# A change to a kernel

A Trainium2 kernel in raw Bass. Each change is traced through the code before it is run; then its result is given, and at the end why.

## The inputs

From the reference program:

~~~python
D_MODEL = 1024
BATCH = 1
SEQ = 256
DEPTH = 1
EPS = 1e-6
D_FF = 2816
MLA_HEADS = 8
MLA_Q_RANK = 384
MLA_KV_RANK = 256
MLA_NOPE = 64
MLA_ROPE = 32
MLA_V = 64
MLA_THETA = 10000.0
MLA_WIDTH = MLA_HEADS * MLA_V
DIL_HEADS = 8
DIL_HEAD_DIM = 64
DIL_PATTERNS = ((128, 1), (512, 4), (2048, 16))
DIL_WIDTH = DIL_HEADS * DIL_HEAD_DIM
ROPE_THETA = 500000.0
ROPE_DIM = DIL_HEAD_DIM // 4
N_BRANCH = 2
Q_BLOCK = 128
NEG = -1e30
IN_SPLITS = (MLA_Q_RANK, MLA_KV_RANK, MLA_ROPE, DIL_WIDTH, DIL_WIDTH, DIL_WIDTH, N_BRANCH * D_MODEL)
IN_DIM = int(sum(IN_SPLITS))
GRID_W = 64
CTX_LEN = 256
CONV_W = 3
M_HEADS = 4
M_HEAD_DIM = 128
M_WIDTH = M_HEADS * M_HEAD_DIM
M_CHUNK = 64
A_HEADS = 4
A_SUB_DIM = 64
A_V_DIM = 2 * A_SUB_DIM
A_WIDTH = A_HEADS * A_V_DIM
ROPE_BASE = 10000.0
ROPE_FREQS = A_SUB_DIM // 4
S_HEADS = 8
S_HEAD_DIM = 64
S_WIDTH = S_HEADS * S_HEAD_DIM
S_GROUPS = 2
S_STATE = 128
S_CHUNK = 64
S_CONV_DIM = S_WIDTH + 2 * S_GROUPS * S_STATE
N_BRANCH_2 = 3
def setup_inputs(seed=0):
    out = dict(first_inputs(seed))
    for name, value in second_inputs(seed + 1).items():
        if name != "x":
            out[name + "_2"] = value
    return out
def setup_inputs(seed=0):
    import zlib
    import numpy as np
    out = dict(_drawn_inputs(seed))
    spreads = {}
    factors = {'ffn2_post_g': 3.69,
     'b_mod_2': 3.35,
     'norm1_g_2': 6.407,
     'norm2_g_2': 5.452,
     'm_conv_w_2': 3.408,
     'm_conv_b_2': 200.0,
     'm_igate_b_2': 200.0,
     'm_fgate_b_2': 2.906,
     'm_norm_g_2': 21.651,
     'a_qnorm_g_2': 8.0,
     'a_knorm_g_2': 8.0,
     'a_lambda_2': 8.0,
     'a_subln_g_2': 22.159,
     's_conv_b_2': 25.104,
     's_d_2': 200.0,
     's_norm_g_2': 8.0}
    for name, (base, spread) in spreads.items():
        noise = np.random.default_rng([zlib.crc32(name.encode()), seed]).standard_normal(out[name].shape)
        drawn = base * np.exp(spread * noise) if base else spread * noise
        out[name] = __import__('jax').numpy.asarray(drawn.astype(out[name].dtype))
    for name, factor in factors.items():
        out[name] = (out[name] * factor).astype(out[name].dtype)
    return out
~~~

## The kernel

This version passes the check below. Parts that the changes do not touch are left out, as marked.

~~~python
from contextlib import ExitStack
import numpy as np
import concourse.bass as bass
from concourse import mybir
F32 = mybir.dt.float32
F32R = mybir.dt.float32r
I32 = mybir.dt.int32
ALU = mybir.AluOpType
ACT = mybir.ActivationFunctionType
AX_X = mybir.AxisListType.X
P = 128
T = 256
TT = 2 * T
D = 1024
DC = D // P
# ... lines 16 to 90 left out
def table_constants():
# ... lines 92 to 113 left out
    inv = (np.float32(10000.0) ** (-np.arange(freqs, dtype=np.float32) / freqs)).astype(np.float32)
# ... lines 115 to 117 left out
    ang = place[(p % 64) // 32][:, :] * inv[p % 16][:, None]
# ... lines 119 to 155 left out
MEM, END_COMMON = regions([
    ("ring", RING * TILE), ("h", DC * T), ("u", DC * TT), ("vec", NVEC), ("cst", NCST),
    ("hidden", 2 * T), ("silu", 2 * T), ("root", T), ("inv", T), ("ones", P), ("small", 448), ("modc", 96),
# ... lines 159 to 179 left out
NORM_COLUMNS = COND_SUMS_CTX + 2 * TILE
# ... lines 181 to 242 left out
def two_blocks(nc, dram):
    with ExitStack() as ctx:
        start = -(-nc.sbuf_base // 32) * 32
        low = ctx.enter_context(nc.sbuf_tensor("low", [P, SPLIT_AT], F32))
        high = ctx.enter_context(nc.sbuf_tensor("high", [P, END_ALL - SPLIT_AT], F32))
# ... lines 248 to 250 left out
        def S(name):
            if name not in sems:
                sems[name] = ctx.enter_context(nc.semaphore(name))
            return sems[name]
# ... lines 255 to 297 left out
        inv = view(MEM, "inv")
# ... lines 299 to 301 left out
        half_gain = place(NORM_COLUMNS + 66, 48)
# ... lines 303 to 306 left out
        tmp = place(MEM["scratch"][0] + 2048, 2048).rearrange("p (a b) -> p a b", a=DC)
# ... lines 308 to 332 left out
        acc = [half_bank(n // 2, n % 2) for n in range(DC)]
        out_acc = acc[:7] + [half_bank(5, 0)]
# ... lines 335 to 345 left out
        merged2 = tmp
# ... lines 347 to 423 left out
        def _(pe):
# ... lines 425 to 483 left out
                pe.wait_ge(S("squares"), SQ_BASE[name] + n)
            def square_sum_ready(name, sem, n):
                if NORM_AT[name]:
                    pe.wait_ge(S("inv_copied"), NORM_AT[name])
                pe.wait_ge(S(sem), n)
            def spread(name):
                i = NORM_AT[name]
                pe.wait_ge(S("inverses"), i + 1)
                for j in range(2):
                    mm = pe.matmul(psum[:, SUMS, T + j * P:T + (j + 1) * P],
                                   inverses[:, 2 * i + j:2 * i + j + 1].broadcast_to([P, P]), ident, start=True, stop=True)
                mm.then_inc(S("spread"), 1)
            def ffn(k):
                base = FC * k
                def gate_up(par, t, more=0, hid=None):
                    if hid is not None:
                        pe.wait_ge(S("hidden_ready"), hid)
                    for a in range(2):
                        w = split_tile(k, t + a, more)
                        if k < 2 and a == 1 and isinstance(more, int) and t == 2:
                            spread(f"ffn{k + 1}_pre")
                        for c_ in range(DC):
                            if k == 0 and isinstance(more, int) and t == 0:
                                pe.wait_ge(S("input_split"), c_ + 1)
                            mm = split_product(half_bank(PJ[par], a), w, slice(c_ * P, (c_ + 1) * P),
                                               (u_hi[:, c_, :], u_lo[:, c_, :]),
                                               c_ == 0, c_ == DC - 1)
                            if k < 2 and a == 0 and c_ == 3 and isinstance(more, int) and t == 2:
                                square_sum_ready(f"ffn{k + 1}_pre", "square_sums", (1, 4)[k])
                                add_squares(f"ffn{k + 1}_pre", sq[:, 0, :], True, True)
                        mm.then_inc(S("tiles_used"), 1)
                def gate_up_first():
                    for c_ in range(DC):
                        pe.wait_ge(S("input_split"), DC * k + c_ + 1)
                        for a in range(2):
                            mm = split_product(half_bank(PJ[0], a), split_tile(k, a), slice(c_ * P, (c_ + 1) * P),
                                               (u_hi[:, c_, :], u_lo[:, c_, :]), c_ == 0 and a == 0, c_ == DC - 1,
                                               skip_group_check=True)
                            if c_ == DC - 1:
                                mm.then_inc(S("tiles_used"), 1)
                def down(par, t, hid, first, last, more=0):
                    w = split_tile(k, t, more)
                    pe.wait_ge(S("hidden_split"), hid)
                    for n in range(DC):
                        mm = split_product(acc[n], w, slice(n * P, (n + 1) * P),
                                           (hidden_hi[:, par, :], hidden_lo[:, par, :]),
                                           first and n % 2 == 0, last, skip_group_check=True)
                        if last and n in (1, 3, 5):
                            mm.then_inc(S("down_pairs"), 1)
                    mm.then_inc(S("tiles_used"), 1)
                if k:
                    gate_up_first()
# ... lines 536 to 542 stand in the diff
                if k == 1:
                    pe.wait_ge(S("post_scaled"), 16)
                if k == 2:
                    pe.wait_ge(S("added"), 8)
                down(0, 4, base + 1, True, False)
                gate_up(0, 5, hid=base + 1)
                down(1, 7, base + 2, False, False)
                gate_up(1, 8, hid=base + 2)
                with pe.Fori(1, FC // 2 - 1) as i:
                    down(0, 4, i * 2 + (base + 1), False, False, i)
                    gate_up(0, 5, i, i * 2 + (base + 1))
                    down(1, 7, i * 2 + (base + 2), False, False, i)
                    gate_up(1, 8, i, i * 2 + (base + 2))
                down(0, 3 * FC - 2, base + FC - 1, False, False)
                down(1, 3 * FC - 1, base + FC, False, True)
            def modulation(k, who, first, last):
                if first == 0:
                    pe.wait_ge(S("cond_steps"), COND_DONE[k])
                for n in range(first, last):
                    g, i = n // DC, n % DC
                    col = 2 * (24 * k + n) + who
                    mm = pe.matmul(psum[:, MOD, col:col + 1], (cond_sums_ctx if who else cond_sums)[g][:, i * P:(i + 1) * P],
                                   ones[:, 0:1], start=True, stop=True)
                if last == (16 if who else 24):
                    mm.then_inc(S("cond_products"), 1)
            def wide(name, toks, lhs, banks):
                for kk in range(4):
                    w = tile_wait(AT[(name, kk)])
                    for n in range(toks):
                        for j in range(2):
                            mm = pe.matmul(psum[:, banks[n], :], lhs(2 * kk + j, n), w[:, j * 512:(j + 1) * 512],
                                           start=kk + j == 0, stop=kk + j == 4)
                    mm.then_inc(S("tiles_used"), 1)
            pe.wait_ge(S("ones_ready"), 1)
            pe.wait_ge(S("ident_loaded"), 16)
            ffn(0)
            pe.wait_ge(S("tables_loaded"), 48)
            add_eps("ffn1_post", "ffn1_pre", 1)
            for n in range(DC):
                squares_ready("ffn1_post", n // 2 + 1)
                add_squares("ffn1_post", sq[:, n, :], False, n == DC - 1)
            spread("ffn1_post")
            modulation(0, 0, 0, 24)
            u1k = lambda k: u1[:, k, :]
            def project(name, out=None, rhs=u1k, **kw):
                bank_free(pe, name)
                cols(tile_of(name), bank(name)[:, 0:T] if out is None else out, rhs, **kw)
            def split_project(name, out=None, hi=lambda k: p1_hi[:, k, :], lo=lambda k: p1_lo[:, k, :], **kw):
                bank_free(pe, name)
                split_cols(tile_of(name), bank(name)[:, 0:T] if out is None else out, hi, lo, **kw)
            for n in range(3):
                split_project(f"cq{n}", chunk_ready=lambda k: pe.wait_ge(S("input_parts"), INPUT_PARTS["mix_pre"] + k + 1))
# ... lines 595 to 726 left out
            for n in range(8):
                split_cols(AT[("out1", n)], out_acc[n], lambda k: p1_hi[:, k, :], lambda k: p1_lo[:, k, :],
                           lambda k: pe.wait_ge(S("input_parts"), INPUT_PARTS["merged1"] + k + 1))
                if n == 2:
                    square_sum_ready("ctx", "square_sums_2", 1)
                    add_squares("ctx", tmp[:, 0, :], True, True)
# ... lines 733 to 896 left out
            def space_sums():
                pe.wait_ge(S("branch_squares"), 2)
                for f in range(4):
                    mm = pe.matmul(psum[:, 6, f // 2 * T:(f // 2 + 1) * T], ones, tmp[:, f, :],
# ... lines 901 to 1029 left out
            def out_chunks(n, first, last, start):
                w = split_weights(AT[("out2", n)])
                for k in range(first, last):
                    pe.wait_ge(S("input_parts"), INPUT_PARTS["merged2"] + k + 1)
                    mm = split_product(out_acc[n], w, slice(k * P, (k + 1) * P), (p1_hi[:, k, :], p1_lo[:, k, :]),
# ... lines 1035 to 1052 left out
        def _(act):
# ... lines 1054 to 1058 left out
            def square_pair(k, src, scale=1.0, to=sq):
                act.activation(to[:, 2 * k:2 * k + 2, :], src, ACT.Square, scale=scale).then_inc(S("squares"), 1)
            def square_chunk(n, src, scale=1.0, to=sq):
                act.activation(to[:, n, :], src, ACT.Square, scale=scale).then_inc(S("squares"), 1)
# ... lines 1063 to 1155 left out
            def copy_bank(name, dst, src=None, func=ACT.Copy, **kw):
                product_ready(act, name)
                act.activation(dst, bank(name)[:, 0:T] if src is None else src, func, **kw).then_inc(read_done(name), 1)
# ... lines 1159 to 1183 left out
            copy_inverse("ffn1_pre", inv)
# ... lines 1185 to 1201 left out
            copy_inverse("ffn1_post", inv)
            for n in range(DC):
                act.wait_ge(S("residual"), n + 1)
# ... lines 1205 to 1235 left out
            copy_inverse("q_norm", inv)
# ... lines 1237 to 1264 left out
            def exps(k):
# ... lines 1266 to 1269 left out
                for j in range(2):
                    src = sbias[:, k % 2, j, :] if k < 8 else psum[:, k % 2, j * T:(j + 1) * T]
                    act.activation(prob[:, k % 2, j, :], src, ACT.Exp, bias=negmax[:, x + j:x + j + 1],
# ... lines 1273 to 1282 left out
            for k in range(16):
                evacuated(act, f"g1_{k}")
                act.activation(gates[:, k, :], rt[:, k % 2 * T:(k % 2 + 1) * T], ACT.Tanh, scale=0.5,
                               bias=bhalf[:, k:k + 1]).then_inc(S("g1_done"), 1)
                if k < 14:
                    weight_upper(AT[("g1", k + 2)])
                if k < 15:
                    exps(k + 1)
                turned(k)
                if k in (5, 7, 9, 11):
                    act.wait_ge(S("ctx_loaded"), 16)
                    i = (k - 5) // 2
                    square_pair(i, ctx_raw[:, 2 * i:2 * i + 2, :], to=tmp)
            merged_upper(merged1, "merged1", {4: [AT[("out1", 0)]], 5: [AT[("out1", 1)]]})
            act.preload_act_table(ACT.Sqrt)
            for n in range(2, 8):
                weight_upper(AT[("out1", n)])
                if n % 2:
                    act.wait_ge(S("tiles_used"), AT[("out1", n - 2)] + 1)
                    square_chunk(n - 3, out_acc[n - 3], 0.5)
                    square_chunk(n - 2, out_acc[n - 2], 0.5)
                if n == 5:
                    take_root("ctx", D)
            copy_inverse("ctx", inv_mix)
            uppers(1, 0, 3)
            act.wait_ge(S("tiles_used"), AT[("out1", 6)] + 1)
            square_chunk(6, out_acc[6], 0.5)
            uppers(1, 3, 4)
            act.wait_ge(S("tiles_used"), AT[("out1", 7)] + 1)
            square_chunk(7, out_acc[7], 0.5)
            take_root("mix_post", D)
            copy_inverse("mix_post", inv)
            for n in range(DC):
                act.wait_ge(S("residual"), 8 + n + 1)
                input_upper(1, n, "ffn2_pre")
                if n % 2:
                    square_pair(n // 2, h[:, n - 1:n + 1, :])
            take_root("ffn2_pre", D)
            uppers(1, 4, RING)
            act.preload_act_table(ACT.Silu)
            copy_inverse("ffn2_pre", inv)
            def shift_ctx(i):
                act.wait_ge(S("prescaled"), i + 1)
                act.activation(p2_hi_ctx[:, bass.ds(i, 1), :], u2[:, bass.ds(i, 1), 0:T], ACT.Identity,
                               bias=modc[:, bass.ds(i, 1), 1:2]).then_inc(S("input_uppers"), 1)
            def tail_2(par):
                if par:
                    weight_upper(AT[("rows", 0)] + 2)
                    act.preload_act_table(ACT.Sqrt)
                else:
                    weight_upper(AT[("rows", 0)])
                    weight_upper(AT[("rows", 0)] + 1)
            ffn(1, shift_ctx, tail_2)
            post_squares(1, sq_late)
# ... lines 1337 to 1346 stand in the diff
            for n in range(DC):
                act.wait_ge(S("prescaled"), 8 + n + 1)
                act.activation(p2_hi[:, n, 1], u2[:, n, T:TT], ACT.Identity, bias=modc[:, n, 0:1])\
                   .then_inc(S("input_uppers"), 1)
            for i in range(3, 5):
                weight_upper(AT[("rows", 0)] + i)
            def conv(i, between=None):
                m, n, wt = CONV[i]
                name = f"{m}{n}"
                wide_ = m in ("mk", "sx") or m == "sb"
                product_ready(act, name)
                table = "mconv" if m in ("mk", "mq") else "sconv"
                dst = conv_dst[m][:, n, :]
                src = bank(name) if wide_ else bank(name)[:, 0:T]
                act.activation(dst, src, ACT.Identity, scale=v(table, 8 + wt)).then_inc(S("conv_center2"), 1)
                evacuated(act, name)
                act.activation(dst, dst, ACT.Silu, bias=v(table + "_b", wt)).then_inc(S("conv_done"), 1)
            for i in range(8):
                weight_upper(AT[("rows", 0)] + i + 5)
                conv(i)
            act.wait_ge(S("rows_z"), 1)
            link(act.activation(sp, z, ACT.Abs))
            link(act.activation(sp, sp, ACT.Exp, scale=-1.0))
            act.activation(sp, sp, ACT.Ln, bias=1.0).then_inc(S("rows_log"), 1)
            for i in range(13, 17):
                weight_upper(AT[("rows", 0)] + i)
            act.wait_ge(S("tiles_used"), AT[("mv", 3)] + 1)
            for n in range(4):
                act.activation(mv[:, n, :], psum[:, n, :], ACT.Copy).then_inc(S("mv_copied"), 1)
            for n in range(4):
                weight_upper(AT[("rows", 0)] + 17 + n)
                copy_bank(f"mo{n}", mo[:, n, :], None, ACT.Tanh, scale=0.5)
            for i in range(8, 16):
                weight_upper(AT[("rows", 0)] + 13 + i)
                conv(i)
            act.wait_ge(S("cols_turned"), 1)
            act.activation(t0, psum[:, 0, :], ACT.Copy).then_inc(S("cols_copied"), 1)
            act.wait_ge(S("cols_turned"), 2)
            for n in range(2):
                act.activation(tc[:, 2 * n:2 * n + 2], psum[:, 1 + n, :], ACT.Copy).then_inc(S("cols_copied"), 1)
            for n in range(4):
                copy_bank(f"sz{n}", sz[:, n, :], None, ACT.Silu)
            def m_scores(hd):
                act.wait_ge(S("m_scores"), hd + 1)
                if hd:
                    act.wait_ge(S("m_weights"), 2 * hd)
                act.activation(mst[:, 0:4, :], psum[:, 2:4, :], ACT.Copy, scale=SCALE_M).then_inc(S("m_scores_part"), 1)
                act.activation(mst[:, 4:6, :], psum[:, 2, :], ACT.Copy, scale=SCALE_M).then_inc(S("m_scores_copied"), 1)
            def m_exps(i):
                act.wait_ge(S("m_masked"), i + 1)
                if i >= 2:
# ... lines 1398 to 1431 left out
            act.activation(tmp[:, 0:4, :], ys, ACT.Square).then_inc(S("branch_squares"), 1)
            copy_bank("aq1", aq[:, 1, :])
            act.wait_ge(S("branch_sums"), 1)
            act.activation(tmp[:, 4:8, :], psum[:, 2:4, :], ACT.Sqrt, scale=1.0 / 128, bias=eps).then_inc(S("branch_roots"), 1)
# ... lines 1436 to 1513 left out
            merged_uppers(5, 7, 8)
            for n in range(2, 8):
                weight_upper(AT[("out2", n)])
                act.wait_ge(S("added"), n - 1)
                square_chunk(n - 2, h[:, n - 2, :])
                if n > 4:
                    upper(2, n - 5)
            for n in (6, 7):
                act.wait_ge(S("added"), n + 1)
                square_chunk(n, h[:, n, :])
            take_root("norm2", D)
            copy_inverse("norm2", inv)
            for n in range(DC):
                act.wait_ge(S("prescaled"), 16 + n + 1)
                act.activation(u_hi[:, n, :], u1[:, n, :], ACT.Identity, bias=modc[:, 24 + n, 0:1])\
                   .then_inc(S("input_upper"), 1)
            uppers(2, 3, RING)
            act.preload_act_table(ACT.Silu)
            ffn_conv()
        @block.vector
        def _(dve):
            steps = [0]
            def link(ins):
                steps[0] += 1
                ins.then_inc(S("vector_steps"), 1)
                dve.wait_ge(S("vector_steps"), steps[0])
            def invert(name):
                i = NORM_AT[name]
                at = slice(2 * i, 2 * i + 2)
                dve.wait_ge(S("roots"), 2 * i + 2)
                dve.reciprocal(inverses[:, at], roots[:, at]).then_inc(S("inverses"), 1)
                if name in ("ffn1_pre", "mix_pre", "ffn2_pre"):
                    dve.scalar_tensor_tensor(out=eps_rows[:, at], in0=roots[:, at],
                                             scalar=EPS if name == "mix_pre" else EPS * D, in1=roots[:, at],
                                             op0=ALU.mult, op1=ALU.mult).then_inc(S("eps_rows"), 1)
            def scale_into(name, dst, src, g, sem, between=lambda n: None, inv_=inv):
                invert(name)
                dve.wait_ge(S("inv_copied"), NORM_AT[name] + 1)
                for n in range(len(src)):
                    dve.scalar_tensor_tensor(out=dst[n], in0=src[n], scalar=g(n), in1=inv_, op0=ALU.mult,
                                             op1=ALU.mult).then_inc(S(sem), 1)
                    between(n)
            def input_sums(name, x):
                for i in range(1, 4):
                    dve.wait_ge(S("squares"), SQ_BASE[name] + i + 1)
                    link(dve.tensor_tensor(x[:, 0:2, :], x[:, 0:2, :], x[:, 2 * i:2 * i + 2, :], ALU.add))
                dve.tensor_tensor(x[:, 0, :], x[:, 0, :], x[:, 1, :], ALU.add).then_inc(S("square_sums"), 1)
            def running_sum(name, n, x):
                dve.wait_ge(S("squares"), SQ_BASE[name] + n + 1)
                ins = dve.tensor_tensor(x[:, 0, :], x[:, 0, :], x[:, n, :], ALU.add)
                if n < 6:
# ... lines 1565 to 1570 stand in the diff
                invert(name)
# ... lines 1572 to 1580 stand in the diff
                dve.tensor_tensor(ring_lo[:, j % RING, :], ring[:, t % RING, :], ring_hi[:, j % RING, :],
                                  ALU.subtract).then_inc(S("lower_ready"), 1)
            def lower_hidden(par, count):
                dve.wait_ge(S("hidden_upper"), count + 1)
                dve.tensor_tensor(hidden_lo[:, par, :], hidden[:, par, :], hidden_hi[:, par, :],
                                  ALU.subtract).then_inc(S("hidden_split"), 1)
            def lower_input(k, n, g):
                dve.wait_ge(S("input_upper"), DC * k + n + 1)
                dve.scalar_tensor_tensor(out=u_lo[:, n, :], in0=h[:, n, :], scalar=v(g, n), in1=u_hi[:, n, :],
                                         op0=ALU.mult, op1=ALU.subtract).then_inc(S("input_split"), 1)
            def lower_shifted(n):
                dve.wait_ge(S("input_upper"), DC * 2 + n + 1)
                dve.scalar_tensor_tensor(out=u_lo[:, n, :], in0=u1[:, n, :], scalar=modc[:, 24 + n, 0:1],
                                         in1=u_hi[:, n, :], op0=ALU.add, op1=ALU.subtract)\
                   .then_inc(S("input_split"), 1)
            def feed_forward(k, product, beside=lambda i, par: None):
                def condition(i, par):
                    beside(i, par)
                    for g in ((0,), (1, 2))[par]:
                        dve.wait_ge(S(f"cond_tile{g}"), i * 16 + (16 * DC * k + 16))
                        dve.wait_ge(S("cond_steps"), i * COND_TURN[k] + COND_FROM[k])
                        for who in ((1, 0) if k == 0 and g < 2 else (0,)):
                            acc_ = (cond_sums_ctx if who else cond_sums)[g]
                            dve.scalar_tensor_tensor(out=acc_, in0=cond_places[g], scalar=small[:, bass.ds(i * 2 + who, 1)],
                                                     in1=acc_, op0=ALU.mult, op1=ALU.add).then_inc(S("cond_steps"), 1)
                for par in range(2):
                    product(par, par, 0)
                    lower(k, 6 + 3 * par)
                    lower_hidden(par, FC * k + par)
                    lower(k, 7 + 3 * par)
                def turn(i, beside):
                    for par in range(2):
                        product(par, i * 2 + (2 + par), i)
                        lower(k, 12 + 3 * par, i)
                        lower_hidden(par, i * 2 + (FC * k + 2 + par))
                        lower(k, 13 + 3 * par, i)
                        beside(i, par)
                if k < 2:
                    with dve.Fori(0, DC) as i:
                        turn(i, condition)
                    turn(DC, lambda i, par: None)
                else:
                    with dve.Fori(0, FC // 2 - 2) as i:
                        turn(i, lambda i, par: None)
                for par in range(2):
                    product(par, FC - 2 + par, 0)
                    lower_hidden(par, FC * k + FC - 2 + par)
            def ffn(k, beside=lambda i, par: None):
                def multiply(par, f, more):
                    gate_done = AT[(f"gate{FFNS[k]}", f)] + 1 if isinstance(f, int) else \
                        more * RING + (AT[(f"gate{FFNS[k]}", 2 + par)] + 1)
# ... lines 1632 to 1636 left out
                    dve.tensor_tensor(silu[:, par, :], half_bank(PJ[par], 0), inv, ALU.mult)\
# ... lines 1638 to 1679 left out
            link(dve.tensor_scalar(half_gain, vec[:, 0:48], 0.5, None, ALU.mult))
# ... lines 1681 to 1755 left out
            def maxima(k):
                dve.wait_ge(S("scores"), k + 1)
                x = 2 * (k % 2)
                src = psum[:, k % 2, :].rearrange("p (j n) -> p j n", j=2)
                if k >= 2:
                    dve.wait_ge(S("exps"), 2 * (k - 1))
                if k < 8:
                    link(dve.scalar_tensor_tensor(out=sbias[:, k % 2], in0=src, scalar=SCALE_64,
                                                  in1=c("dil_bias", TT).rearrange("p (j n) -> p j n", j=2),
                                                  op0=ALU.mult, op1=ALU.add))
                    src = sbias[:, k % 2]
                link(dve.tensor_reduce(dmax[:, x:x + 2], src, AX_X, ALU.max))
# ... lines 1768 to 1797 left out
                    out(k - 1)
            out(15)
            for n in range(8):
                name = f"m1_{n}"
                product_ready(dve, name)
                link(dve.scalar_tensor_tensor(out=rt[:, 0:T], in0=gates[:, n, :], scalar=1.0, in1=bank(name)[:, 0:T],
                                              op0=ALU.add, op1=ALU.mult))
                dve.scalar_tensor_tensor(out=rt[:, T:TT], in0=gates[:, 8 + n, :], scalar=1.0, in1=bank(name)[:, T:TT],
                                         op0=ALU.add, op1=ALU.mult).then_inc(read_done(name), 1)
                evacuated(dve, name)
                dve.tensor_tensor(merged1[:, n, :], rt[:, 0:T], rt[:, T:TT], ALU.add).then_inc(S("merged"), 1)
                dve.wait_ge(S("merged"), n + 1)
                if n:
                    input_lower(INPUT_PARTS["merged1"] + n - 1, p1_lo[:, n - 1, :], merged1[:, n - 1, :], p1_hi[:, n - 1, :])
            input_lower(INPUT_PARTS["merged1"] + 7, p1_lo[:, 7, :], merged1[:, 7, :], p1_hi[:, 7, :])
            dve.wait_ge(S("input_parts"), INPUT_PARTS["merged1"] + DC)
            clear_sums(1)
            def modulated_gain(n, m, who, g):
                link(dve.scalar_tensor_tensor(out=gmod[:, 8 * n:8 * n + 8], in0=modc[:, m:m + 8, who], scalar=1.0,
                                              in1=vec[:, VEC[g]:VEC[g] + 8], op0=ALU.add, op1=ALU.mult))
            running_sum("mix_post", 1, sq)
            running_sum("mix_post", 2, sq)
            invert("ctx")
            running_sum("mix_post", 3, sq)
            running_sum("mix_post", 4, sq)
            lower(1, 0)
            running_sum("mix_post", 5, sq)
            lower(1, 1)
            running_sum("mix_post", 6, sq)
            lower(1, 2)
            lower(1, 3)
            post("mix_post", lambda n: lower_input(1, n - 3, "ffn2_pre") if n >= 3 else None)
            for n in range(DC - 3, DC):
                lower_input(1, n, "ffn2_pre")
            input_sums("ffn2_pre", sq)
            lower(1, 4)
            invert("ffn2_pre")
            lower(1, 5)
            mod_copy(0, 16, 1, 2)
            dve.wait_ge(S("mod_ready"), 2)
            modulated_gain(0, 8, 1, "norm1")
            modulated_gain(1, 8, 0, "norm1")
            def condition_ctx(i, par):
                if par == 0:
                    dve.scalar_tensor_tensor(out=u2[:, bass.ds(i, 1), 0:T], in0=ctx_raw[:, bass.ds(i, 1), :],
                                             scalar=gmod[:, bass.ds(i, 1)], in1=inv_mix.unsqueeze(1), op0=ALU.mult,
                                             op1=ALU.mult).then_inc(S("prescaled"), 1)
                else:
                    dve.wait_ge(S("input_uppers"), i + (INPUT_PARTS["ctx"] + 1))
                    dve.scalar_tensor_tensor(out=p2_lo_ctx[:, bass.ds(i, 1), 0:T], in0=u2[:, bass.ds(i, 1), 0:T],
                                             scalar=modc[:, bass.ds(i, 1), 1:2], in1=p2_hi_ctx[:, bass.ds(i, 1), :],
# ... lines 1849 to 1857 stand in the diff
                                         in1=p2_hi[:, n, 1], op0=ALU.add, op1=ALU.subtract).then_inc(S("input_parts"), 1)
            scale_into("norm1", [u2[:, n, T:TT] for n in range(DC)], [h[:, n, :] for n in range(DC)],
                       lambda n: gmod[:, 8 + n:9 + n], "prescaled", lambda n: input_lower_2(n - 2) if n >= 2 else None)
            input_lower_2(DC - 2)
            input_lower_2(DC - 1)
            mod_copy(24, 48, 0, 3)
            dve.wait_ge(S("mod_ready"), 3)
            modulated_gain(2, 32, 0, "norm2")
            link(dve.tensor_scalar(mhalf, modc[:, 16:24, 0], 0.5, None, ALU.mult))
            product_ready(dve, "rows")
            rows = bank("rows")
            for a, swap in ((0, False), (64, False), (32, True), (96, True)):
                for s in range(2):
                    o = T * (1 - s if swap else s)
                    ins = dve.tensor_copy(raw[a:a + 32, o:o + T], rows[a:a + 32, s * T:(s + 1) * T])
                    if a == 96 and s == 1:
                        ins.then_inc(read_done("rows"), 1)
                        evacuated(dve, "rows")
                    else:
                        link(ins)
            dve.tensor_scalar(z, raw, c("sign", 1), row_bias, ALU.mult, ALU.add).then_inc(S("rows_z"), 1)
            def conv(i):
                m, n, wt = CONV[i]
                name = f"{m}{n}"
                wide_ = m in ("mk", "sx", "sb")
                table = "mconv" if m in ("mk", "mq") else "sconv"
                dst = conv_dst[m][:, n, :]
                src = bank(name) if wide_ else bank(name)[:, 0:T]
                if wide_:
                    dst, src = (a.rearrange("p (s t) -> p s t", s=2) for a in (dst, src))
                lo, hi = ((slice(None), slice(None), slice(0, T - 1)), (slice(None), slice(None), slice(1, T))) if wide_ \
                    else ((slice(None), slice(0, T - 1)), (slice(None), slice(1, T)))
                dve.wait_ge(S("conv_center2"), i + 1)
                link(dve.scalar_tensor_tensor(out=dst[hi], in0=src[lo], scalar=v(table, wt), in1=dst[hi], op0=ALU.mult,
                                              op1=ALU.add))
                dve.scalar_tensor_tensor(out=dst[lo], in0=src[hi], scalar=v(table, 16 + wt), in1=dst[lo], op0=ALU.mult,
                                         op1=ALU.add).then_inc(read_done(name), 1)
            for i in range(8):
                conv(i)
            dve.wait_ge(S("rows_log"), 1)
            link(dve.scalar_tensor_tensor(out=sp, in0=z, scalar=0.0, in1=sp, op0=ALU.max, op1=ALU.add))
            link(dve.tensor_scalar(da, sp, row_coef, None, ALU.mult))
            fw, bw = slice(0, 32), slice(32, 64)
            one = lambda n, a: ones[a:a + 32, 0:1].broadcast_to([32, n])
            link(dve.tensor_tensor_scan(bsum[fw, :], one(TT, 0), da[fw, :], 0.0, ALU.mult, ALU.add))
            link(dve.tensor_tensor_scan(bsum[bw, ::-1], one(TT, 32), da[bw, ::-1], 0.0, ALU.mult, ALU.add))
            product_ready(dve, "ish")
            dve.scalar_tensor_tensor(out=r0[0:64, :], in0=bank("ish")[0:64, :], scalar=v("row_ibias", 0, 0, 64),
                                     in1=bsum[0:64, :], op0=ALU.add, op1=ALU.subtract).then_inc(read_done("ish"), 1)
            evacuated(dve, "ish")
            link(dve.tensor_tensor_scan(mrow[fw, :], r0[fw, :], r0[fw, :], 0.0, ALU.max, ALU.max))
# ... lines 1909 to 1953 left out
            def m_out(i):
# ... lines 1955 to 1958 left out
                dst = inv if d else ym[:, hd, :]
                dve.tensor_tensor(dst, psum[:, 6 + d, 0:T], silu[:, d, :], ALU.mult).then_inc(S("m_out"), 1)
                if d:
                    dve.wait_ge(S("m_out"), i + 1)
                    link(dve.tensor_tensor(ym[:, hd, :], ym[:, hd, :], inv, ALU.add))
# ... lines 1964 to 2014 left out
            link(dve.reciprocal(tmp[:, 4:8, :], tmp[:, 4:8, :]))
            for n in range(4):
                link(dve.scalar_tensor_tensor(out=ym[:, n, :], in0=ym[:, n, :], scalar=g_half[:, n:n + 1],
                                              in1=tmp[:, 4 + n, :], op0=ALU.mult, op1=ALU.mult))
# ... lines 2019 to 2136 left out
            for n in range(DC):
                dve.wait_ge(S("tiles_used"), AT[("out2", n if n > 5 else n | 1)] + 1)
                dve.scalar_tensor_tensor(out=h[:, n, :], in0=out_acc[n], scalar=mhalf[:, n:n + 1], in1=h[:, n, :],
# ... lines 2140 to 2142 left out
                if n > 4:
                    lower(2, n - 5)
            scale_into("norm2", [u1[:, n, :] for n in range(DC)], [h[:, n, :] for n in range(DC)],
                       lambda n: gmod[:, 16 + n:17 + n], "prescaled", lambda n: lower_shifted(n - 2) if n >= 2 else None)
            lower_shifted(DC - 2)
            lower_shifted(DC - 1)
            for j in range(3, RING):
                lower(2, j)
            ffn_conv()
            for n in range(DC):
                if n < 6:
                    dve.wait_ge(S("down_pairs"), 6 + n // 2 + 1)
                else:
                    dve.wait_ge(S("tiles_used"), AT[("down3", FC - 1)] + 1)
                dve.scalar_tensor_tensor(out=h[:, n, :], in0=acc[n], scalar=modc[:, 40 + n, 0:1], in1=h[:, n, :],
                                         op0=ALU.mult, op1=ALU.add).then_inc(S("result_ready"), 1)
        @block.gpsimd
        def _(pool):
            def weights_lower(first, last):
                at = lambda t: SPLIT_INDEX[t if isinstance(t, int) else AT[t]]
                for i in range(at(first), at(last) + 1):
                    t = SPLIT_TILES[i]
                    pool.wait_ge(S("weight_uppers"), i + 1)
                    pool.tensor_tensor(tile_lo[:, t % RING, :], ring[:, t % RING, :], weight_place(t),
                                       ALU.subtract).then_inc(S("weights_split"), 1)
                pool.wait_ge(S("weights_split"), at(last) + 1)
            def lower(k, j, more=0):
                t = AT[(f"gate{FFNS[k]}", 0)] + j
                pool.wait_ge(S("upper_ready"), more * RING + (3 * FC * k + j + 1))
                pool.tensor_tensor(ring_lo[:, j % RING, :], ring[:, t % RING, :], ring_hi[:, j % RING, :],
                                   ALU.subtract).then_inc(S("lower_ready_2"), 1)
            def feed_forward(k):
                after = (2, 4, 5) if k == 0 else (1, 2, 3)
                if k < 2:
                    for g in range(3):
                        pool.dma_start(cond_places[g], dram["conditioning"][3 * DC * k + g]).then_inc(S(f"cond_tile{g}"), 16)
                for par in range(2):
                    lower(k, 8 + 3 * par)
                if k < 2:
                    with pool.Fori(0, DC - 1) as i:
                        for par in range(2):
                            lower(k, 14 + 3 * par, i)
                            for g in ((0,), (1, 2))[par]:
                                pool.wait_ge(S("cond_steps"), i * COND_TURN[k] + (COND_FROM[k] + after[g]))
                                pool.dma_start(cond_places[g], dram["conditioning"][bass.ds(i * 3 + (3 * DC * k + 3 + g), 1)]
                                               .rearrange("a p n -> (a p) n")).then_inc(S(f"cond_tile{g}"), 16)
                    for i in (DC - 1, DC):
                        for par in range(2):
                            lower(k, 14 + 3 * par, i)
                else:
                    with pool.Fori(0, FC // 2 - 2) as i:
# ... lines 2194 to 2203 stand in the diff
                ins.then_inc(S("pool_steps"), 1)
                pool.wait_ge(S("pool_steps"), steps[0])
            def context_sums():
                for i in range(1, 4):
                    pool.wait_ge(S("squares"), SQ_BASE["ctx"] + i + 1)
                    link(pool.tensor_tensor(tmp[:, 0:2, :], tmp[:, 0:2, :], tmp[:, 2 * i:2 * i + 2, :], ALU.add))
                pool.tensor_tensor(tmp[:, 0, :], tmp[:, 0, :], tmp[:, 1, :], ALU.add).then_inc(S("square_sums_2"), 1)
# ... lines 2211 to 2222 stand in the diff
            pool.wait_ge(S("colr_zero"), 1)
            def causal(name, n, x, d):
                pool.wait_ge(S(f"{name}_args"), n + 1)
                a = arg[:, x, 2:4, :] if d == 0 else arg[:, x, 0:2, :]
                sgn = 1 - 2 * d
                pool.affine_select(out=a, in_=a, compare_op=ALU.is_ge, fill=NEG, base=0,
# ... lines 2229 to 2235 stand in the diff
                causal("m", i, i % 2, i % 2)
            for hd in range(8):
                for d in range(2):
                    causal("s", 2 * hd + d, d, d)
            pool.wait_ge(S("s_masked"), 16)
            weights_lower(AT[("wm", 0)], AT[("out2", 7)])
            feed_forward(2)
def two_pi_parts():
    parts, rest = [], TWO_PI
    for _ in range(3):
        e = 2.0 ** (int(np.floor(np.log2(rest))) - 7)
        parts.append(float(np.floor(rest / e) * e))
        rest -= parts[-1]
    return parts + [float(np.float32(rest))]
def _chunks(a):
    return np.ascontiguousarray(np.asarray(a).reshape(-1, P).T)
def _stream(x):
    w1, w2 = x["w_in"][0], x["w_in_2"][0]
    o1 = np.cumsum([0, Q_RANK, KV_RANK, ROPE_D, 512, 512, 512, 2048])
    o2 = np.cumsum([0, 1024, 512, 512, 16, 512, 512, 512, 512, 1024, 16, 3072])
    rows = np.zeros((D, P), np.float32)
    for d in range(2):
        rows[:, ROW_I[d]:ROW_I[d] + 4] = w2[:, o2[3] + 8 * d:o2[3] + 8 * d + 4]
        rows[:, ROW_F[d]:ROW_F[d] + 4] = w2[:, o2[3] + 8 * d + 4:o2[3] + 8 * d + 8]
        rows[:, ROW_DT[d]:ROW_DT[d] + 8] = w2[:, o2[9] + 8 * d:o2[9] + 8 * d + 8]
    up = x["w_up_2"][0]
    mats = {
        "gate1": x["ffn1_w_gate"][0], "up1": x["ffn1_w_up"][0], "down1": x["ffn1_w_down"][0],
        "gate2": x["ffn2_w_gate"][0], "up2": x["ffn2_w_up"][0], "down2": x["ffn2_w_down"][0],
        "gate3": up[:, FF:], "up3": up[:, :FF], "down3": x["w_down_2"][0],
        "cq": w1[:, o1[0]:o1[1]], "ckv": w1[:, o1[1]:o1[2]], "dq": w1[:, o1[3]:o1[4]], "dk": w1[:, o1[4]:o1[5]],
        "dv": w1[:, o1[5]:o1[6]], "g1": w1[:, o1[6]:], "uk": x["w_uk"][0], "uv": x["w_uv"][0],
        "wa": x["w_branch_a"][0], "wb": x["w_branch_b"][0], "out1": x["w_out"][0],
        "rows": rows, "mq": w2[:, 0:512], "mk": w2[:, 512:1024], "mv": w2[:, o2[1]:o2[2]],
        "mo": w2[:, o2[2]:o2[3]], "aq": w2[:, o2[4]:o2[5]], "ak": w2[:, o2[5]:o2[6]], "av": w2[:, o2[6]:o2[7]],
        "sz": w2[:, o2[7]:o2[8]], "sx": w2[:, o2[8]:o2[8] + 512], "sb": w2[:, o2[8] + 512:o2[8] + 768],
        "sc": w2[:, o2[8] + 768:o2[9]], "g2": w2[:, o2[10]:], "wm": x["w_branch_m_2"][0],
        "wat": x["w_branch_a_2"][0], "ws": x["w_branch_s_2"][0], "out2": x["w_out_2"][0]}
    out = np.empty((NT, P, TILE), np.float32)
    for t, (m, kind, n) in enumerate(ORDER):
        w = mats[m]
        if kind == "cols":
            a = w[:, n * P:(n + 1) * P].reshape(DC, P, P).transpose(1, 0, 2)
        elif kind == "down":
            a = w[n * P:(n + 1) * P]
        elif kind == "wide":
            a = w[2 * n * P:2 * (n + 1) * P].reshape(2, P, 512).transpose(1, 0, 2)
        elif kind == "small":
            a = w.reshape(2, P, 512).transpose(1, 0, 2)
        else:
            a = w[:, 2 * n * P:2 * (n + 1) * P].reshape(4, P, 2, P).transpose(1, 2, 0, 3)
        out[t] = a.reshape(P, TILE)
    return out
def _vectors(x):
# ... lines 2290 to 2292 left out
    for name, src in [("ffn1_pre", "ffn1_pre_g"), ("ffn1_post", "ffn1_post_g"), ("mix_pre", "mix_pre_g"),
# ... lines 2294 to 2298 left out
        put(name, _chunks(x[src]))
# ... lines 2300 to 2337 left out
~~~

## The check

Each version is built for the chip and then run in the instruction-level simulator with its race detector on. The run must end, and the outputs must be finite and agree with the reference within bounds. A version can fail by a data race, a semaphore race, a deadlock, NaN or inf, wrong values, a read of memory that it has not written, or a refusal by the build. The simulator fills memory that was never written with NaN and refuses most reads of bytes that still belong to an earlier tile.

## Change 1, to the kernel above

~~~diff
--- before.py
+++ after.py
@@ -536,7 +536,7 @@
                 else:
                     gate_up(0, 0)
                 if k == 1:
-                    pe.wait_ge(S("post_scaled"), 16)
+                    pe.wait_ge(S("residual"), 16)
                 if k == 2:
                     pe.wait_ge(S("added"), 8)
                 gate_up(1, 2)
@@ -1337,10 +1337,7 @@
             take_root_deferred("ffn2_post")
             copy_inverse("ffn2_post", inv)
             for n in range(DC):
-                if n < 4:
-                    act.wait_ge(S("residual"), 16 + n + 1)
-                else:
-                    act.wait_ge(S("residual_late"), n - 3)
+                act.wait_ge(S("residual"), 16 + n + 1)
                 square_chunk(n, h[:, n, :], to=sq_late)
             take_root("norm1", D)
             copy_inverse("norm1", inv)
@@ -1565,6 +1562,10 @@
                     link(ins)
                 else:
                     ins.then_inc(S("square_sums"), 1)
+            def add_residual(p, n):
+                dve.wait_ge(S("post_scaled"), 8 * p + n + 1)
+                dve.tensor_tensor(h[:, n, :], (out_acc if p == 1 else acc)[n], h[:, n, :], ALU.add)\
+                   .then_inc(S("residual"), 1)
             def post(name, between=lambda n: None):
                 p = POSTS.index(name)
                 g = VEC[name]
@@ -1572,9 +1573,12 @@
                 dve.wait_ge(S("inv_copied"), NORM_AT[name] + 1)
                 for n in range(DC):
                     src = (out_acc if p == 1 else acc)[n]
-                    dve.scalar_tensor_tensor(out=src if p == 2 and n >= 4 else tmp[:, n, :], in0=src, scalar=half_gain[:, g + n:g + n + 1], in1=inv,
+                    dve.scalar_tensor_tensor(out=src, in0=src, scalar=half_gain[:, g + n:g + n + 1], in1=inv,
                                              op0=ALU.mult, op1=ALU.mult).then_inc(S("post_scaled"), 1)
+                    if n:
+                        add_residual(p, n - 1)
                     between(n)
+                add_residual(p, DC - 1)
             def lower(k, j, more=0):
                 t = AT[(f"gate{FFNS[k]}", 0)] + j
                 dve.wait_ge(S("upper_ready"), more * RING + (3 * FC * k + j + 1))
@@ -1849,9 +1853,6 @@
                                              op0=ALU.add, op1=ALU.subtract).then_inc(S("input_parts"), 1)
             ffn(1, condition_ctx)
             post("ffn2_post")
-            for n in range(4, DC):
-                dve.wait_ge(S("post_scaled"), 16 + n + 1)
-                dve.tensor_tensor(h[:, n, :], acc[n], h[:, n, :], ALU.add).then_inc(S("residual_late"), 1)
             def input_lower_2(n):
                 dve.wait_ge(S("input_uppers"), INPUT_PARTS["norm1"] + n + 1)
                 dve.scalar_tensor_tensor(out=p2_lo[:, n, 1], in0=u2[:, n, T:TT], scalar=modc[:, n, 0:1],
@@ -2194,10 +2195,6 @@
                         for par in range(2):
                             lower(k, 14 + 3 * par, i)
                 pool.wait_ge(S("lower_ready_2"), LOWERS_2 * (k + 1))
-            def add_residual(p):
-                for n in range(4 if p == 2 else DC):
-                    pool.wait_ge(S("post_scaled"), 8 * p + n + 1)
-                    pool.tensor_tensor(h[:, n, :], tmp[:, n, :], h[:, n, :], ALU.add).then_inc(S("residual"), 1)
             steps = [0]
             def link(ins):
                 steps[0] += 1
@@ -2211,12 +2208,11 @@
             pool.wait_ge(S("cond_ready"), 1)
             feed_forward(0)
             weights_lower(AT[("cq", 0)], AT[("cq", 0)] + 2)
-            add_residual(0)
             pool.wait_ge(S("square_sums"), 2)
             weights_lower(AT[("cq", 0)] + 3, AT[("g1", 13)])
             context_sums()
             weights_lower(AT[("g1", 14)], AT[("out1", 7)])
-            add_residual(1)
+            pool.wait_ge(S("residual"), 16)
             feed_forward(1)
             pool.wait_ge(S("prescaled"), DC)
             pool.memset(colr[64:P], 0.0).then_inc(S("colr_zero"), 1)
@@ -2229,7 +2225,6 @@
                                    pattern=[[-sgn * P, 2], [sgn, T]], channel_multiplier=-sgn)\
                     .then_inc(S(f"{name}_masked"), 1)
             weights_lower(AT[("rows", 0)], AT[("rows", 0)] + 2)
-            add_residual(2)
             pool.wait_ge(S("input_parts"), INPUT_PARTS["norm1"] + DC)
             weights_lower(AT[("rows", 0)] + 3, AT[("sz", 3)])
             for i in range(8):
~~~

### Trace

1. Hunks in order.
- PE, `ffn(1)`: the wait before `gate_up(1, 2)` and the first `down` moves from `post_scaled` 16 to `residual` 16.
- ACT, norm1 squares: chunks 4 to 7 wait on `residual` 21 to 24 instead of `residual_late` 1 to 4.
- DVE: a new `add_residual(p, n)` reads the accumulator in PSUM and `h`, writes `h`, and increments `residual`.
- DVE `post`: the scaled product always goes back to its own PSUM half bank. `tmp` is not written. The add of chunk n-1 follows the scale of chunk n, and chunk 7 is added at the end.
- DVE: the `residual_late` loop goes.
- Pool: the definition of `add_residual` goes with three calls; the second call becomes a wait on `residual` 16.

2. Are the operands legal? The scale has `in0=src` in PSUM, `in1=inv` from the SBUF region, and a pointer scalar from `half_gain`. The add has one PSUM input and `h` in SBUF. The Trainium skill's PSUM page allows a VectorE instruction one tensor input from PSUM and 4-byte writes there. The new loop uses the form the old one used for n = 4 to 7, now also for p = 0 and 1. `out_acc[7]` is `half_bank(5, 0)`, and it is picked consistently by both helpers.

3. Does the add read a finished product? For p = 0: scale 0 gives `post_scaled` 1. Scale 1 gives 2, then `add_residual(0, 0)` waits for 8*0+0+1 = 1. Middle trip n = 4: scale 4, then the add of 3 waits for 4. Last: the add of 7 waits for 8, which scale 7 gives. For p = 1 the last wait is 16, for p = 2 it is 24. DVE alone increments the semaphore in these lines, in queue order, so value v names one scale. The VectorE page warns that DRAIN does not make a same-engine read-after-write safe; here the semaphore wait does.

4. The `residual` counts. Eight per post: 1-8, 9-16, 17-24, all by DVE. ACT waits n+1, 8+n+1 and 16+n+1, so the values match, chunks 4 to 7 of p = 2 included (21 to 24). No mixing of Pool and DVE increments remains, since all three Pool calls are gone.

5. Can the lagged add form a cycle in `mix_post`? At n = 3: scale 3, add 2 (`residual` 11), then `lower_input(1, 0)` waits `input_upper` 9, and ACT needs only `residual` 9. At n = 7: add 6 gives 15, and `lower_input(1, 4)` needs 13. After the loop add 7 gives 16, then chunks 5 to 7 follow. Each demand lies behind what DVE already issued. The `between` of `ffn1_post`, if any, lies in lines left out.

6. PE `residual` 16. `gate_up_first` needs `input_split` 9 to 16, which the sequence in step 5 supplies. The new wait then holds `gate_up(1, 2)` and `down(0, 4, ...)` until add 7 has completed, so no matmul of theirs overwrites `acc` or bank 5 half 0 before its last DVE reader. During `gate_up_first` PE writes only `PJ[0]`. DVE was already reading banks 0 to 3 and 5 in that window, through the scales of n = 4 to 7, so `PJ[0]` in one of the late ones would have collided before. What about an early one? The first input is released at n = 3, when scale 3 has finished bank 1 but add 3 is still to come. Only `PJ[0]` equal to 1 would be harmed, and `down` accumulates in banks 0 to 3 while `gate_up` writes the PJ banks, so PJ lies outside them.

7. ACT against DVE in PSUM. The squares of `out_acc` end before `take_root`, and `invert` waits for the roots, so the in-place write comes after those reads. The inverse copy is fenced by `inv_copied`. ACT then reads `h`, not the accumulators.

8. Lost Pool waits. First call: `post_scaled` 1 to 8 went; the next line waits `square_sums` 2. The input sums of `ffn1_pre` give 1 and PE expects 4 for `ffn2_pre`, so value 2 lies in between, consistent with the mix_pre sum, which needs all of the new `h`. Second call: replaced by `residual` 16, so the `cond_places` DMAs and `lower` in `feed_forward(1)` start no earlier than before. Third call: followed by `input_parts` at norm1 + DC, which rests on `norm1` and hence on all of `residual` 24. Each gate is at least as late.

9. `tmp` and `h`. With `tmp` out of `post`, the context squares by ACT and `context_sums` have one fewer neighbour, and no printed reader expects post products in `tmp`. Writers of `h` are now DVE itself, each behind its own wait on `post_scaled` and so after its own earlier reads; ACT reads of old `h` precede the roots that `invert` waits for.

10. Banks after p = 0. PE runs `modulation` into `MOD`, then `cq0`, whose chunk k waits `input_parts` mix_pre + k + 1. If those inputs are made per chunk, `cq0` may begin while DVE still adds later chunks; it would have to sit in a bank whose adds trail by one. `bank()` and `bank_free` are left out. `cq1` comes after all eight inputs, hence after `residual` 8.

11. Banks after p = 2. Formerly banks 0 and 1 were free at `post_scaled` 20, and banks 2 and 3 were held until `residual_late`. Now all are held until `residual` 24. Could PE write a context half of `rows` into bank 0 or 1 early? The PE lines there are left out. A product needing norm1 input waits for `norm1`, whose squares need `residual` 24, so that path closes; an early context-only product is not visible.

12. Weighing. Counts, order, operand rules and removed waits all close on printed lines. The riskiest new access is DVE's in-place product and read in banks 0 to 3 and 5 lasting longer; for `ffn(1)` the line `pe.wait_ge(S("residual"), 16)` closes it, and elsewhere the dependence of the next input on `residual` does. The remaining doubt is a bank conflict in unprinted PE lines. The forecast is a pass.

Verdict before the run: it passes the check (chance of passing: 80 in 100).

### Result

The version passed the check. It also gave the right result on a Trainium2 chip.

## Why change 1 passed

A near version failed with a data race:

~~~text
RaceCondition: Single-core race (core 0)
WRITE(high) without proper synchronization with prior op READ(late_parts_53) which is PE instruction #2821, but this WRITE is only synchronized with PE instructions through #2745. The current op is SDMA packets on SWDGE queue 0 (qPoolDynamic) engines 0,1,2,3,4,5,6,7,8,9,10,11,12,13,14,15 (#25 on engine 0).
Prior Instruction I-2252 :  PE Matmult out=[dt.float32@psum_set+2560:[[4096, 128], [1, 256]]] in=[dt.float32r@late_parts_53_set:[[2048, 128], [1, 256]], dt.float32r@parts_49_set+5120:[[17408, 128], [1, 128]]] start_tensor_calc=False stop_tensor_calc=False tile_size=(128, 128) tile_position=(0, 0) 
[cut]
~~~

From that version to this one:

~~~diff
--- before.py
+++ after.py
@@ -2213,4 +2213,5 @@
             context_sums()
             weights_lower(AT[("g1", 14)], AT[("out1", 7)])
+            pool.wait_ge(S("residual"), 16)
             feed_forward(1)
             pool.wait_ge(S("prescaled"), DC)
~~~

The easiest place to break was Pool's entry into `feed_forward(1)`. It begins with `pool.dma_start(cond_places[g], ...)`, and the removed `add_residual(1)` had held Pool there through its `post_scaled` waits, up to 16. Without it, `weights_lower(AT[("g1", 14)], AT[("out1", 7)])` waits only for weight splits, which can finish before PE has used them.

The near version lacks only `pool.wait_ge(S("residual"), 16)`. Its message names a PE read of `late_parts_53` and a later SWDGE write of `high`. PSUM offset 2560 is bank 5, half 0, which is `out_acc[7]`. The write is #25 on its engine. `feed_forward(0)` issues 3 + 7*3 = 24 such DMAs, so this is likely one of the first of `feed_forward(1)`, landing on the `p1_lo` operand of `out1` chunk 7. The overlap is from the message; the layout is left out.

The added wait closes it. `residual` 16 follows all of `post("mix_post")`, whose `invert` waits for roots. Before that root ACT waits `act.wait_ge(S("tiles_used"), AT[("out1", 7)] + 1)`, so the PE reads are over. The rule is from the message: a DMA write must be synchronized with the earlier PE read of those bytes.

The trace in hindsight. The forecast was right. Step 8 decided it: `residual` 16 replaces the second call, so the `cond_places` DMAs "start no earlier than before". It did not name the PE reads of `p1_lo` that this protects, and step 12 put the main risk in PSUM instead.

Step 6, "banks 0 to 3 and 5 in that window, through the scales of n = 4 to 7", is false: those scales read banks 2, 3 and 5. Step 11, "Now all are held until `residual` 24", is false: bank 0's last add gives 18, bank 1's gives 20.

Steps 10 and 11 rested on left-out PE lines, step 6 on an inferred `PJ`, and step 8 on an inferred `square_sums` count. The simulator's pass settles for its run that no bank conflict arose there. On the chip only the right result is known.

To carry over. When a block of compute is moved off a queue that later issues DMAs, list the waits that went with it and name which earlier reads of the DMA's destination each one covered.
